# A change to a kernel

A Trainium2 kernel in Tile. Each change is traced through the code before it is run; then its result is given, and at the end why.

## The inputs

From the reference program:

~~~python
D_MODEL = 2048
BATCH = 1
SEQ = 1024
DEPTH = 1
DEC_BATCH = 1
DEC_SEQ = 32
PAST_LEN = 2048
CHUNK = 64
D_MIX = D_MODEL
W_GROUP = D_MIX // 4
W_A = W_GROUP
P_A = 64
H_A = W_A // P_A
N_A = 128
G_A = 2
K_A = 4
CONV_DIM_A = W_A + 2 * G_A * N_A
W_B = W_GROUP
D_B = 64
H_B = W_B // D_B
Q_BLOCK = 128
W_C = W_GROUP
H_C = 4
DH_C = W_C // H_C
K_C = 4
W_D = D_MIX - W_A - W_B - W_C
K_D = 31
SPLIT_SIZES = (W_A, CONV_DIM_A, H_A, W_B, W_B, W_B, W_B, W_C, W_C, H_C, H_C, W_D, W_D, W_D)
IN_COLS = sum(SPLIT_SIZES)
ALPHA = (2 * DEPTH) ** 0.25
BETA = (8 * DEPTH) ** -0.25
EPS = 1e-5
kernel_name = "hybrid_streaming_encoder_step"
~~~

The reference program's inputs, by name, type and shape:

~~~text
x_prompt: float32 [1, 1024, 2048]
x_sample: float32 [1, 32, 2048]
cache_k: float32 [1, 1, 2048, 8, 64]
cache_v: float32 [1, 1, 2048, 8, 64]
state_conv_a: float32 [1, 1, 3, 1024]
state_ssm: float32 [1, 1, 8, 64, 128]
state_conv_c: float32 [1, 1, 3, 512]
state_mlstm_c: float32 [1, 1, 4, 128, 128]
state_mlstm_n: float32 [1, 1, 4, 128]
state_mlstm_m: float32 [1, 1, 4]
state_conv_d: float32 [1, 1, 30, 512]
c_prompt: float32 [1, 2048]
c_sample: float32 [1, 2048]
w_mod: float32 [1, 2048, 6144]
b_mod: float32 [1, 6144]
w_in: float32 [1, 2048, 6160]
conv_a_w: float32 [1, 4, 1024]
conv_a_b: float32 [1, 1024]
dt_bias: float32 [1, 8]
a_log: float32 [1, 8]
d_skip: float32 [1, 8]
norm_a_w: float32 [1, 512]
conv_c_w: float32 [1, 4, 512]
conv_c_b: float32 [1, 512]
wq_c: float32 [1, 4, 128, 128]
wk_c: float32 [1, 4, 128, 128]
wv_c: float32 [1, 4, 128, 128]
ig_bias: float32 [1, 4]
fg_bias: float32 [1, 4]
norm_c_w: float32 [1, 512]
skip_c: float32 [1, 512]
conv_d_w: float32 [1, 31, 512]
conv_d_b: float32 [1, 512]
ln_d_g: float32 [1, 512]
ln_d_b: float32 [1, 512]
w_out: float32 [1, 2048, 2048]
ln_g: float32 [1, 2048]
ln_b: float32 [1, 2048]
~~~

## The kernel

This version passes the check below. Parts that the changes do not touch are left out, as marked.

~~~python
import concourse.bass as bass
import concourse.tile as tile
from concourse import mybir
from concourse._compat import with_exitstack
from concourse.masks import make_identity
F32 = mybir.dt.float32
F32R = mybir.dt.float32r
AF = mybir.ActivationFunctionType
ALU = mybir.AluOpType
PSUM = bass.MemoryType.PSUM
DRAM = bass.MemoryType.DRAM
P = 128
D = 2048
KD = D // P
SMP = 32
PAST = 2048
EPS = 1e-5
ALPHA = 2.0 ** 0.25
QSCALE = 0.125
KSCALE = 128.0 ** -0.5
CLAMP = 80.0
_CST = {}
# ... lines 23 to 31 left out
NCST = _n
T_ZA, T_XA, T_BA, T_CA = 0, 4, 8, 10
T_Q, T_K, T_V, T_G = 12, 16, 20, 24
T_XC, T_ZC = 28, 32
T_AD, T_BD, T_GD = 36, 40, 44
ORDER = (
# ... lines 38 to 47 left out
SLOT = 608
@with_exitstack
def step_kernel(ctx, tc, xp, xs, cst, wmss, wmg, bgate, win, wsm, wout, lng, lnb, ck, cv,
# ... lines 51 to 54 left out
    cp = ctx.enter_context(tc.tile_pool(name="cp", bufs=1))
    up = ctx.enter_context(tc.tile_pool(name="up", bufs=KD))
    wp = ctx.enter_context(tc.tile_pool(name="wp", bufs=3))
    io = ctx.enter_context(tc.tile_pool(name="io", bufs=20))
    wk = ctx.enter_context(tc.tile_pool(name="wk", bufs=13))
    sp = ctx.enter_context(tc.tile_pool(name="sp", bufs=2))
    dp = ctx.enter_context(tc.tile_pool(name="dp", bufs=1, space=DRAM))
    ps_ip = ctx.enter_context(tc.tile_pool(name="ps_ip", bufs=3, space=PSUM))
    ps_z = ctx.enter_context(tc.tile_pool(name="ps_z", bufs=2, space=PSUM))
    ps_s = ctx.enter_context(tc.tile_pool(name="ps_s", bufs=2, space=PSUM))
    ps_a = ctx.enter_context(tc.tile_pool(name="ps_a", bufs=1, space=PSUM))
    uid = [0]
    def nm(s):
        uid[0] += 1
        return f"{s}_{uid[0]}"
    def IO(s="io"):
        return io.tile([P, SLOT], F32, tag="io", name=nm(s))
    def WK(s="wk", shape=None):
        return wk.tile(shape or [P, SLOT], F32, tag="wk", name=nm(s))
    def ZT(s="z"):
        return ps_z.tile([P, 512], F32, tag="z", name=nm(s))
    def ST(s="s"):
        return ps_s.tile([P, 512], F32, tag="s", name=nm(s))
    def AT(s="a"):
        return ps_a.tile([P, 512], F32, tag="a", name=nm(s))
    def SM(w, s="sm", bufs=2, tag=None):
        return sp.tile([P, w], F32, tag=tag or f"sm_{s}", name=nm(s), bufs=bufs)
    def g4(ap, n):
        return ap.rearrange("p (a b) -> p a b", a=n)
    V = nc.vector
    A = nc.scalar
    G = nc.gpsimd
    T = nc.tensor
    cs = cp.tile([P, NCST], F32, name="cs")
    nc.sync.dma_start(cs, cst)
    def C(name, i=0, n=1):
        o, w = _CST[name]
        return cs[:, o + i:o + i + n]
    ident = cp.tile([P, P], F32, name="ident")
    make_identity(nc, ident)
    ones = cp.tile([P, P], F32, name="ones")
    G.memset(ones, 1.0)
    tri = cp.tile([P, P], F32, name="tri")
    G.affine_select(out=tri, in_=ones, pattern=[[1, P]], compare_op=ALU.is_ge, fill=0.0,
                    base=0, channel_multiplier=-1)
    eps = cp.tile([P, 1], F32, name="eps")
    G.memset(eps, EPS)
    mhalf = cp.tile([P, 1], F32, name="mhalf")
    G.memset(mhalf, -0.5)
    sel1 = cp.tile([P, 64], F32, name="sel1")
    sel2 = cp.tile([P, 64], F32, name="sel2")
    tmpsel = cp.tile([P, 64], F32, name="tmpsel")
    for sel, (s0, s1) in ((sel1, (0, 16)), (sel2, (32, 48))):
        G.affine_select(out=sel, in_=ones[:, :64], pattern=[[-1, 64]], compare_op=ALU.is_equal,
                        fill=0.0, base=-s0, channel_multiplier=1)
        G.affine_select(out=tmpsel, in_=ones[:, :64], pattern=[[-1, 64]], compare_op=ALU.is_equal,
                        fill=0.0, base=-s1, channel_multiplier=1)
        G.tensor_tensor(sel, sel, tmpsel, op=ALU.add)
    sgn = cp.tile([P, 1], F32, name="sgn")
    G.memset(sgn, 1.0)
    G.memset(sgn[32:64, :], -1.0)
    sbias = cp.tile([P, 1], F32, name="sbias")
    G.tensor_tensor(sbias, C("rb"), sgn, op=ALU.mult)
    mulc = cp.tile([P, 1], F32, name="mulc")
    A.activation(mulc, C("ral"), AF.Exp)
    V.tensor_scalar(mulc, mulc, -1.0, None, op0=ALU.mult)
    cT = g4(C("cT", 0, 32), KD)
    cpad = cp.tile([P, 2 * KD + 30], F32, name="cpad")
    V.memset(cpad[:, 2 * KD:], 0.0)
    V.tensor_copy(cpad[:, 0:2 * KD], C("cT", 0, 32))
    mhi = cp.tile([6, 1], F32, name="mhi")
    mlo = cp.tile([6, 1], F32, name="mlo")
    G.affine_select(out=mhi, in_=ones[0:6, 0:1], pattern=[[0, 1]], compare_op=ALU.is_ge, fill=0.0,
                    base=2, channel_multiplier=-1)
    V.tensor_scalar(mlo, mhi, -1.0, 1.0, op0=ALU.mult, op1=ALU.add)
    sel64 = cp.tile([P, 64], F32, name="sel64")
    G.tensor_tensor(sel64, ident[:, 0:64], ident[:, 64:128], op=ALU.add)
    shiftH = cp.tile([P, KD, 2], F32R, name="shiftH")
    shiftL = cp.tile([P, KD, 2], F32R, name="shiftL")
    biasT = cp.tile([P, 49, 2], F32, name="biasT")
    scale1 = cp.tile([P, KD, 2], F32, name="scale1")
    ca_car = cp.tile([P, 8, 3], F32, name="ca_car")
    cc_car = cp.tile([P, 4, 3], F32, name="cc_car")
    cd_car = cp.tile([P, 4, 30], F32, name="cd_car")
    cas_o = cp.tile([P, 8, 3], F32, name="cas_o")
    ccs_o = cp.tile([P, 4, 3], F32, name="ccs_o")
    cds_o = cp.tile([P, 4, 30], F32, name="cds_o")
    hstate = [cp.tile([P, 256], F32, name=f"hst{g}") for g in range(2)]
    cnst = [cp.tile([P, 130], F32, name=f"cn{h}") for h in range(4)]
    mcar = cp.tile([64, 1], F32, name="mcar")
    ksc = dp.tile([4, P, 512], F32, name="ksc")
    vsc = dp.tile([4, P, 512], F32, name="vsc")
    ysc = [dp.tile([KD, P, 544], F32, name=f"ysc{h}") for h in range(2)]
    gsc = dp.tile([2, D], F32, name="gsc")
    usc = dp.tile([KD, P, 512], F32, name="usc")
    gpk = [dp.tile([4, P, 544], F32, name=f"gpk{h}") for h in range(2)]
    def behind(ins, other):
        if other is not None:
            tc.add_manual_dep(ins.ins, other.ins.name, mybir.DependencyInfo(
                mybir.DependencyClass.NoSync, mybir.DependencyReason.DATA), reason="order")
        return ins
    inorder = tc.keep_in_program_order
    begun = [None]
    def mod_sum(o, kq, ws):
        for i in (3, 0, 1, 2):
            c0 = 2 * (4 * kq + i)
            yield T.matmul(o[32 * i:32 * i + 32], cpad[:, c0:c0 + 32], ws[i][:, 0:512], start=(kq == 0),
                           stop=(kq == 3), skip_group_check=True)
    def mod_group(g, part):
        o = ZT("mod")
        for kq in range(4):
            ws = []
            for i in range(4):
                wr = IO("wmr")
                nc.gpsimd.dma_start(wr[:, 0:512], wmss[g, 4 * kq + i, part])
                ws.append(wr)
                if i < 3:
                    yield 1
            with tc.high_priority():
                after = None
                for mm in mod_sum(o, kq, ws):
                    after = behind(mm, after)
            yield 1
        mod_columns(g, part, o, lambda i: i)
    def mod_columns(g, part, o, pin):
        pc = ST("modc")
        mr = WK("mr")
        V.tensor_copy(mr[:, 0:512], o)
        for j in range(4):
            pin(T.transpose(pc[:, j * P:(j + 1) * P], mr[:, j * P:(j + 1) * P], ident))
        cols = SM(8, "mods")
        V.tensor_reduce(g4(cols, 4), pc.rearrange("p (j i t) -> p j t i", j=4, i=4)[:, :, 0:2, :],
                        axis=mybir.AxisListType.X, op=ALU.add)
        ks = slice(4 * g, 4 * g + 4)
        if part == 1:
            V.scalar_tensor_tensor(scale1[:, ks, :], g4(cols, 4), 1.0,
                                   C("bmod", 16 + 4 * g, 4).to_broadcast([P, 4, 2]), op0=ALU.add, op1=ALU.add)
        else:
            sh = SM(8, "shf")
            V.tensor_tensor(g4(sh, 4), g4(cols, 4), C("bmod", 4 * g, 4).to_broadcast([P, 4, 2]), op=ALU.add)
            V.tensor_copy(shiftH[:, ks, :], g4(sh, 4))
            V.tensor_tensor(shiftL[:, ks, :], g4(sh, 4), shiftH[:, ks, :].bitcast(F32), op=ALU.subtract)
            for k in range(4 * g, 4 * g + 4):
                shift_columns(0, k)
    def load_norm(src, rows, keep):
        tiles = []
        for q in range(4):
            if keep and q < 3:
                t = up.tile([P, 546], F32, tag=("uh", "ul")[(len(keep) + q) % 2], name=nm("x"))
            else:
                t = WK("x")
            d = nc.sync.dma_start(t[:rows, 0:512], src[:, q * 512:(q + 1) * 512])
            if keep:
                inorder(d)
            tiles.append(t)
        st = SM(24, "bst", 3)
        for q in range(4):
            V.bn_stats(st[:rows, q * 6:(q + 1) * 6], tiles[q][:rows, 0:512])
        mv = SM(2, "bmv", 10)
        V.bn_aggr(mv[:rows], st[:rows])
        rs = SM(1, "brs", 10)
        A.activation(rs[:rows], mv[:rows, 1:2], AF.Sqrt, bias=eps[:rows])
        V.reciprocal(rs[:rows], rs[:rows])
        if keep:
            nb = SM(1, "bnb", 3)
            V.scalar_tensor_tensor(nb[:rows], mv[:rows, 0:1], -1.0, rs[:rows], op0=ALU.mult, op1=ALU.mult)
            for q in range(4):
                x = tiles[q][:rows, 0:512]
                if q % 2:
                    V.tensor_scalar(x, x, rs[:rows], nb[:rows], op0=ALU.mult, op1=ALU.add)
                else:
                    A.activation(x, x, AF.Identity, bias=nb[:rows], scale=rs[:rows])
        return tiles, mv, rs
    U = {}
    def new_u(h, k):
        U[h, k] = (up.tile([P, 546], F32R, tag="uh", name=nm("uh")), up.tile([P, 546], F32R, tag="ul", name=nm("ul")))
        return U[h, k]
    def shift_columns(h, k):
        uh, ul = U[h, k]
        G.tensor_copy(uh[:, 0:2], shiftH[:, k, :].bitcast(F32))
        G.tensor_copy(ul[:, 0:2], shiftL[:, k, :].bitcast(F32))
    def turn_x(xts, k):
        q, o = divmod(k, 4)
        xT = up.tile([P, 546], F32, tag=("uh", "ul")[k % 2], name=nm("xT")) if k < KD - 1 else IO("xT")
        pt = ST("xt")
        for t in range(4):
            inorder(T.transpose(pt[:, t * P:(t + 1) * P], xts[t][0][q][:, o * P:(o + 1) * P], ident))
# ... lines 242 to 249 left out
    def build_u0(xT, k):
        uh, ul = new_u(0, k)
        x, h = xT[:, 0:512], uh[:, 2:514]
        A.activation(h, x, AF.Copy, scale=scale1[:, k, 0:1])
        x2, h2 = xT[:, 512:544], uh[:, 514:546]
        A.activation(x2, x2, AF.Copy, scale=scale1[:, k, 1:2])
        G.tensor_copy(h2, x2)
        return (V.scalar_tensor_tensor(ul[:, 2:514], x, scale1[:, k, 0:1], h.bitcast(F32), op0=ALU.mult, op1=ALU.subtract),
                G.tensor_tensor(ul[:, 514:546], x2, h2.bitcast(F32), op=ALU.subtract))
    def prepare_u1(sts, k):
# ... lines 260 to 264 left out
        yield 1
        pt = ST("xt")
        for t in range(4):
            T.transpose(pt[:, t * P:(t + 1) * P], x4[:, t, :], ident)
# ... lines 269 to 271 left out
    def build_u1(k):
        with tc.high_priority():
            uf = WK("uf")
            nc.sync.dma_start(uf[:, 0:512], usc[k])
            uh, ul = new_u(1, k)
            A.copy(uh[:, 2:514], uf[:, 0:512])
            V.tensor_tensor(ul[:, 2:514], uf[:, 0:512], uh[:, 2:514].bitcast(F32), op=ALU.subtract)
            shift_columns(1, k)
    def split_w(src, shape, pool=None):
        wr = wp.tile(shape, F32, tag="wr", name=nm("wr"), bufs=2)
        nc.sync.dma_start(wr, src)
        p, th, tl = (pool, "io", "io") if pool else (wp, "wh", "wl")
        wh = p.tile(shape, F32R, tag=th, name=nm("wh"))
        wl = p.tile(shape, F32R, tag=tl, name=nm("wl"))
        A.copy(wh, wr)
        V.tensor_tensor(wl, wr, wh.bitcast(F32), op=ALU.subtract)
        return wh, wl, wr
    def spans(h, shift):
        if h == 0:
            return ((0, 0, 2, 274), (274, 272, 0, 272)) if shift else ((2, 0, 0, 272), (274, 272, 0, 272))
        return ((0, 0, 2, 258), (258, 256, 0, 256)) if shift else ((2, 0, 0, 512),)
    def col_tile(h, tid, shift=None):
        if shift is None:
            shift = h == 0
        src = win[tid]
        with tc.high_priority():
            w = [split_w(src[:, q * 1024:(q + 1) * 1024].rearrange("p (a b) -> p a b", a=8), [P, 8, P])
                 for q in range(2)]
        res = []
        sp_ = spans(h, shift)
        for i, (c0, t0, o, n) in enumerate(sp_):
            pt = ps_ip.tile([P, 512], F32, tag="ip", name=nm("ip"))
# ... lines 304 to 316 left out
    def evac(res, fn, tid, gap=0, base=0):
        with tc.high_priority():
            for pt, t0, n in res:
                m = min(n, 512 - t0)
                fn(base + t0, pt[:, 0:m], biasT[:, tid, 0:1])
                if n > m:
                    fn(base + 512 + gap, pt[:, m:n], biasT[:, tid, 1:2])
    def act_to(dst, func):
        def fn(o, p, b):
            A.activation(dst[:, o:o + p.shape[1]], p, func, bias=b)
        return fn
    def dve_to(dst):
        def fn(o, p, b):
            V.tensor_scalar(dst[:, o:o + p.shape[1]], p, b, None, op0=ALU.add)
        return fn
    R = {}
    def narrow(h):
        w = 544 if h == 0 else 512
        wb, hi = [], []
        with tc.high_priority():
            for q in range(2):
                wr = wp.tile([P, 8, P], F32, tag="wr", name=nm("wr"), bufs=2)
                nc.sync.dma_start(wr, wsm[:, q * 1024:(q + 1) * 1024].rearrange("p (a b) -> p a b", a=8))
                b_ = wp.tile([P, 8, P], F32R, tag="wh", name=nm("wb"))
                h_ = wp.tile([P, 8, P], F32R, tag="wl", name=nm("whi"))
# ... lines 342 to 351 left out
        for c0, t0, o, n in spans(h, h == 0):
            pt = ps_ip.tile([P, 512], F32, tag="ip", name=nm("ipn"))
# ... lines 354 to 363 left out
        for c0, n in ((0, 512),) if h else ((0, 272), (272, 272)):
            p1 = ST("sel1")
            T.matmul(p1[0:64, 0:n], sel1, raw[:, c0:c0 + n], start=True, stop=True)
            A.activation(v[0:64, c0:c0 + n], p1[0:64, 0:n], AF.Identity, bias=sbias[0:64], scale=sgn[0:64])
            p2 = ST("sel2")
            T.matmul(p2[0:64, 0:n], sel2, raw[:, c0:c0 + n], start=True, stop=True)
            A.activation(irow[0:64, c0:c0 + n], p2[0:64, 0:n], AF.Identity, bias=C("rig")[0:64])
# ... lines 371 to 399 left out
        bm = sp.tile([64, 5, 130], F32, tag="bm", name=nm("bm"), bufs=1)
# ... lines 401 to 416 left out
        acd = dp.tile([8, 544], F32, name=f"acd{h}")
        bmd = dp.tile([4, nch, 130], F32, name=f"bmd{h}")
# ... lines 419 to 421 left out
        col = sp.tile([P, 5, 32], F32, tag="col", name=nm("col"), bufs=2)
        for c in range(nch):
            c0 = c * P
            n = P if c < 4 else SMP
            pc = ST("rt")
            T.transpose(pc[0:n, 0:64], acu[0:64, c0:c0 + n], ident[0:64, 0:64])
            T.transpose(pc[0:n, 64:128], v[0:64, c0:c0 + n], ident[0:64, 0:64])
# ... lines 429 to 434 left out
    mprev0 = cp.tile([64, 1], F32, name="mprev0")
    def conv_in(h, tap, car, st, j):
        t = IO("cin")
        if h == 0:
            V.memset(t[:, 0:tap - 1], 0.0)
            V.tensor_copy(t[:, tap - 1 + 512:2 * (tap - 1) + 512], st)
        else:
            V.tensor_copy(t[:, 0:tap - 1], car[:, j, :])
        return t
    def conv_run(h, t, tap, wname, j, bname):
        acc = IO("cv")
        n = 512 if h == 1 else 512 + tap - 1 + SMP
        V.tensor_scalar(acc[:, 0:n], t[:, 0:n], C(wname, j * tap), C(bname, j), op0=ALU.mult, op1=ALU.add)
        for i in range(1, tap):
            V.scalar_tensor_tensor(acc[:, 0:n], t[:, i:i + n], C(wname, j * tap + i), acc[:, 0:n],
                                   op0=ALU.mult, op1=ALU.add)
        return acc
    def conv_keep(h, t, tap, car, so, j):
        p = tap - 1
        G.tensor_copy(car[:, j, :], t[:, 512:512 + p])
        if h == 0:
            G.tensor_copy(so[:, j, :], t[:, 512 + p + SMP:512 + 2 * p + SMP])
    YA = {}
    def a_unit(h, g):
        tiles = {}
        for name, tid, j in (("B", T_BA + g, 4 + g), ("C", T_CA + g, 6 + g),
                             ("x0", T_XA + 2 * g, 2 * g), ("x1", T_XA + 2 * g + 1, 2 * g + 1)):
            res = yield from col_tile(h, tid)
            t = conv_in(h, 4, ca_car, C("sta", 3 * j, 3), j)
            evac(res, dve_to(t), tid, gap=3, base=3)
# ... lines 465 to 471 left out
        for j in range(2):
            res = yield from col_tile(h, T_ZA + 2 * g + j)
            zt = IO("za")
            evac(res, act_to(zt, AF.Silu), T_ZA + 2 * g + j, gap=3)
# ... lines 476 to 482 left out
        H = hstate[g]
        nch = 5 if h == 0 else 4
        def weights(c, n, cc):
# ... lines 486 to 492 left out
            A.activation(wss[0:n], wss[0:n], AF.Exp)
            px = ST("px")
            T.transpose(px[0:n, 0:128], tiles["x0"][:, cc], ident)
            T.transpose(px[0:n, 128:256], tiles["x1"][:, cc], ident)
# ... lines 497 to 502 left out
            bt = sp.tile([P, P], F32, tag="bt", name=nm("bt"))
            A.copy(bt[0:n], px[0:n, 256:384])
            pg = ST("pg")
            T.matmul(pg[0:n, 0:n], tiles["B"][:, cc], tiles["C"][:, cc], start=True, stop=True)
            gt = sp.tile([P, P], F32, tag="gt", name=nm("gt"))
            V.tensor_tensor(gt[0:n, 0:n], pg[0:n, 0:n], tri[0:n, 0:n], op=ALU.mult)
            L = WK("L", [P, 4, P])
# ... lines 510 to 521 left out
        def outputs(c, n, cc, L, xd, bt, el, ce):
            first = h == 0 and c == 0
            Hc = H
            if c == 4:
                Hc = sp.tile([P, 256], F32, tag="hs", name=nm("hs"), bufs=1)
                nc.sync.dma_start(Hc, ssmT[:, g * 256:(g + 1) * 256])
            py = ZT("py")
            for j in range(2):
                for st in range(1 if first else 2):
# ... lines 531 to 539 left out
            for j in range(2):
                V.scalar_tensor_tensor(yg[j][:, cc], tiles[f"x{j}"][:, cc], C("dsk", 2 * g + j),
                                       py[:, j * P:j * P + n], op0=ALU.mult, op1=ALU.add)
            pst = ST("pst")
            T.matmul(pst[:, 0:256], bt[0:n], xd[0:n, 1, :], start=True, stop=True)
            if first:
# ... lines 546 to 570 left out
    def rsq(dst, src, scale):
        A.activation(dst, src, AF.Sqrt, bias=eps, scale=scale)
        V.reciprocal(dst, dst)
    def add4(tiles, n):
        s = WK("sum")
        G.tensor_tensor(s[:, 0:n], tiles[0][:, 0:n], tiles[1][:, 0:n], op=ALU.add)
        G.tensor_tensor(s[:, 0:n], s[:, 0:n], tiles[2][:, 0:n], op=ALU.add)
        G.tensor_tensor(s[:, 0:n], s[:, 0:n], tiles[3][:, 0:n], op=ALU.add)
        return s
    def sum_channels(s, n):
        out = []
        for c0 in range(0, n, 512):
            m = min(512, n - c0)
            pt = ST("sum")
            T.matmul(pt[:, 0:m], ones, s[:, c0:c0 + m], start=True, stop=True)
            out.append((pt, c0, m))
        return out
    def put_y(h, row, t, gap):
        nc.sync.dma_start(ysc[h][row, :, 0:512], t[:, 0:512])
        if h == 0:
            nc.sync.dma_start(ysc[h][row, :, 512:544], t[:, 512 + gap:544 + gap])
# ... lines 592 to 625 left out
    SQ = {}
    def parts(t, name, n=512):
        th = io.tile([P, 512], F32R, tag="io", name=nm(name + "h"))
        tl = io.tile([P, 512], F32R, tag="io", name=nm(name + "l"))
        A.copy(th, t[:, 0:n])
        V.tensor_tensor(tl, t[:, 0:n], th.bitcast(F32), op=ALU.subtract)
        return th, tl
    def products(out, x, y, start, stop):
        T.matmul(out, x[0], y[0], start=start, stop=False)
        T.matmul(out, x[0], y[1], start=False, stop=False)
        T.matmul(out, x[1], y[0], start=False, stop=stop)
    def b_gate(p):
        res = yield from col_tile(0, T_G + p, False)
        keep_gate(p, res)
        yield 2
    def keep_gate(p, res):
        t = WK("graw")
        with tc.high_priority():
            for pt, t0, n in res:
                A.copy(t[:, t0:t0 + n], pt)
        nc.sync.dma_start(gpk[0][p], t[:, 0:544])
    def b_unit(h, p):
        n = 544 if h == 0 else 512
        tt = {}
        for name, tid in (("q", T_Q + p), ("k", T_K + p), ("v", T_V + p)):
            res = yield from col_tile(h, tid)
            t = IO(name)
            evac(res, act_to(t, AF.Identity) if name == "q" else dve_to(t), tid)
            tt[name] = t
            yield 2 if (h, name) == (0, "v") else 1
        if h == 1:
            res = yield from col_tile(h, T_G + p, True)
            gs = WK("g")
            evac(res, act_to(gs, AF.Silu), T_G + p)
            nc.sync.dma_start(gpk[1][p, :, 0:512], gs[:, 0:512])
            yield 2
        q, k, v = tt["q"], tt["k"], tt["v"]
        qs, ks_ = parts(q, "q"), parts(k, "k")
        nc.sync.dma_start(o_kp[p * P:(p + 1) * P, h * 512:(h + 1) * 512], k[:, 0:512])
        pv = ST("pv")
        for t in range(4):
            T.transpose(pv[:, t * P:(t + 1) * P], v[:, t * P:(t + 1) * P], ident)
# ... lines 668 to 672 left out
        if h == 0:
            nc.sync.dma_start(ksc[p], k[:, 0:512])
            nc.sync.dma_start(vsc[p], vt[:, 0:512])
            nc.sync.dma_start(o_ks[p * P:(p + 1) * P, :], k[:, 512:544])
            pv2 = ST("pv2")
            T.transpose(pv2[0:SMP, 0:P], v[:, 512:544], ident)
            vs = sp.tile([SMP, P], F32, tag="vs", name=nm("vs"), bufs=4)
# ... lines 680 to 684 left out
            qb = sp.tile([P, SMP], F32, tag="qb", name=nm("qb"), bufs=2)
            G.tensor_copy(qb, q[:, 512:544])
            ks = sp.tile([P, SMP], F32, tag="ks", name=nm("ks"), bufs=4)
# ... lines 688 to 696 left out
        def front(i, st, kk, m, dg):
            def diag(s, kp):
                b = slice(i * P, (i + 1) * P)
                G.affine_select(out=s[:, b], in_=s[:, b], pattern=[[-1, P]], compare_op=ALU.is_gt,
                                fill=0.0, base=0, channel_multiplier=1)
                G.affine_select(out=kp[:, b], in_=kp[:, b], pattern=[[-1, P]], compare_op=ALU.is_gt,
                                fill=1.0, base=0, channel_multiplier=1)
            w = []
            for j in range(2):
                d = slice(64 * j, 64 * j + 64)
                z = ZT("z")
                products(z[:, 0:max(m, 256)], [t[d, i * P:(i + 1) * P] for t in qs],
                         [t[d, 0:max(m, 256)] for t in kk], True, True)
# ... lines 710 to 712 left out
        def turned(w, m):
            wts = []
            for b0 in range(0, m // P, 2):
                nb = min(2, m // P - b0)
                c = slice(0, 2 * nb * P)
                pw = ST("wt")
                for b in range(nb):
                    for j in range(2):
# ... lines 721 to 758 left out
    def b_sample(gq):
# ... lines 760 to 762 left out
        def diag(s, kp):
            for b in range(4):
                r = slice(32 * b, 32 * b + 32)
                G.affine_select(out=s[r, 0:SMP], in_=s[r, 0:SMP], pattern=[[-1, SMP]], compare_op=ALU.is_gt,
                                fill=0.0, base=0, channel_multiplier=1)
                G.affine_select(out=kp[r, 0:SMP], in_=kp[r, 0:SMP], pattern=[[-1, SMP]], compare_op=ALU.is_gt,
                                fill=1.0, base=0, channel_multiplier=1)
        def back(blk, w, vc):
            pw = ST("wts")
            nb = 1 if blk == 4 else 4
            kn = SMP if blk == 4 else P
# ... lines 774 to 784 left out
        for blk in (4, 3, 2, 1, 0):
            n = SMP if blk == 4 else 512
            kc, vc = [], []
            if blk < 4:
# ... lines 789 to 792 left out
                for j in range(2):
# ... lines 794 to 797 left out
                    vc.append(t)
            z = ZT("zs")
            after = None
            for x in (2, 3, 0, 1):
                j, r = x // 2, slice(64 * (x % 2), 64 * (x % 2) + 64)
                rhs = prs[j][1][r, :] if blk == 4 else kc[j][r, 0:512]
                after = behind(T.matmul(z[32 * x:32 * x + 32, 0:n], prs[j][0][r, :], rhs,
                                        start=True, stop=True, skip_group_check=True), after)
            w, carry = stick(z[:, 0:n], P, n, diag if blk == 4 else None, carry)
# ... lines 807 to 811 left out
        ys = sp.tile([P, 64], F32, tag="ysb", name=nm("ysb"), bufs=1)
        V.tensor_copy(ys, pa[:, 0:64])
        pt = ST("yst")
        T.transpose(pt[0:64, 0:P], ys, ident)
        yt = sp.tile([64, P], F32, tag="ysc", name=nm("ysc"), bufs=1)
# ... lines 817 to 820 left out
    def c_unit(h, hd):
        n = 512 if h == 1 else 547
        res = yield from col_tile(h, T_XC + hd)
        xt = conv_in(h, 4, cc_car, C("stc", 3 * hd, 3), hd)
        evac(res, dve_to(xt), T_XC + hd, gap=3, base=3)
# ... lines 826 to 828 left out
        yield 1
        res = yield from col_tile(h, T_ZC + hd)
        zc = IO("zc")
        evac(res, act_to(zc, AF.Silu), T_ZC + hd, gap=3)
# ... lines 833 to 839 left out
        for s0, m in segs:
            pq = ZT("pq")
            T.matmul(pq[:, 0:m], wq[:, 0, :], xv[:, s0:s0 + m], start=True, stop=True)
            A.copy(qt[:, s0:s0 + m], pq[:, 0:m])
            pk = ZT("pk")
            T.matmul(pk[:, 0:m], wq[:, 1, :], xv[:, s0:s0 + m], start=True, stop=True)
            V.tensor_scalar(kt[:, s0:s0 + m], pk[:, 0:m], KSCALE, None, op0=ALU.mult)
        v1 = WK("v1", [P, 4, 130])
        G.memset(v1[:, :, 128:130], 1.0)
        pv = ST("pvc")
        for c in range(4):
            T.matmul(pv[:, c * P:(c + 1) * P], xt[:, 3 + c * P:3 + (c + 1) * P], wq[:, 2, :], start=True, stop=True)
# ... lines 852 to 855 left out
        if h == 0:
            v1s = sp.tile([SMP, 130], F32, tag="v1s", name=nm("v1s"), bufs=1)
            G.memset(v1s[:, 128:130], 1.0)
            pv2 = ST("pvc2")
            T.matmul(pv2[0:SMP, 0:P], xt[:, 518:550], wq[:, 2, :], start=True, stop=True)
            V.tensor_copy(v1s[:, 0:128], pv2[0:SMP, 0:P])
            bms = sp.tile([P, 1, 130], F32, tag="bms", name=nm("bms"), bufs=1)
# ... lines 863 to 866 left out
        def back(hn, o, L):
            ph = ST("ph")
            T.transpose(ph[:, 0:L], hn[0:L], ident[0:L, 0:L])
            A.copy(hT[:, o:o + L], ph[:, 0:L])
        todo = None
        for cf, nn, v1t, bmt in lists:
            L = P if cf < 4 else SMP
            t0 = 0 if cf < 4 else 515
            pS = ST("pS")
            for c in range(nn):
                cc = slice(t0 + c * P, t0 + c * P + L)
                T.matmul(pS[0:L, c * P:c * P + L], kt[:, cc], qt[:, cc], start=True, stop=True)
            W = WK("W", [P, 4, P])
# ... lines 880 to 894 left out
            else:
                G.tensor_tensor(qg[:, 0, 0:L], qt[:, t0:t0 + L], ge[:, 0, 0:L], op=ALU.mult)
            pk = ST("pkt")
            for c in range(nn):
                T.transpose(pk[0:L, c * P:(c + 1) * P], kt[:, t0 + c * P:t0 + c * P + L], ident)
# ... lines 900 to 905 left out
            if cf == 4:
                CN = sp.tile([P, 130], F32, tag="cns", name=nm("cns"), bufs=1)
                nc.sync.dma_start(CN[:, 0:128], mcT[:, hd * P:(hd + 1) * P])
                V.tensor_copy(CN[:, 128:129], C("mn", hd))
            else:
                CN = cnst[hd]
            yield 1
            for c in range(nn):
                first = h == 0 and cf + c == 0
                pn = ZT("pn")
                T.matmul(pn[0:L, 0:129], W[0:L, c, 0:L], v1t[0:L, c, 0:129] if cf < 4 else v1t[0:L, 0:129],
                         start=True, stop=first)
                if not first:
                    T.matmul(pn[0:L, 0:129], qg[:, c, 0:L], CN[:, 0:129], start=False, stop=True)
                pc = ST("pc")
                T.matmul(pc[:, 0:129], kw[0:L, c, :], v1t[0:L, c, 0:129] if cf < 4 else v1t[0:L, 0:129],
                         start=True, stop=True)
# ... lines 923 to 940 left out
                hn = sp.tile([P, P], F32, tag="hn", name=nm("hn"))
# ... lines 942 to 961 left out
    YD = {}
    def d_unit(h, j):
        res = yield from col_tile(h, T_BD + j)
        sb = IO("sb")
        evac(res, act_to(sb, AF.Sigmoid), T_BD + j, gap=30, base=30)
        yield 1
        res = yield from col_tile(h, T_AD + j)
        t = conv_in(h, 31, cd_car, C("std", 30 * j, 30), j)
        def mul(o, p, b):
            c = slice(o, o + p.shape[1])
            V.scalar_tensor_tensor(t[:, c], p, b, sb[:, c], op0=ALU.add, op1=ALU.mult)
# ... lines 973 to 984 left out
    def d_gate(h, j):
        res = yield from col_tile(h, T_GD + j)
        gd = IO("gd")
        evac(res, act_to(gd, AF.Silu), T_GD + j, gap=30)
        if h == 0:
            V.memset(gd[:, 512:542], 0.0)
        YD[h, j].append(gd)
        yield 2
# ... lines 993 to 998 left out
        for t, _ in tl:
# ... lines 1000 to 1003 left out
        for t, _ in tl:
# ... lines 1005 to 1019 left out
    def gate(b):
# ... lines 1021 to 1031 left out
        bg = WK("bg")
        pt = ST("pgate")
        after = None
        for j in range(2):
            r = slice(32 * j, 32 * j + 32)
            nc.sync.dma_start(bg[32 * j:32 * j + 1, 0:512], bgate[None, b * 512:(b + 1) * 512])
            after = behind(T.matmul(pt[r, :], ones[:, 0:32], acc[j][:, 0:512], start=True, stop=True,
                                    skip_group_check=True), after)
        gr = WK("gr")
# ... lines 1041 to 1044 left out
    Y, YS, OST, VAL = {}, {}, {}, {}
    def load_y(h, k):
# ... lines 1047 to 1056 left out
        yh = up.tile([P, 546], F32R, tag="uh", name=nm("yh"))
        yl = up.tile([P, 546], F32R, tag="ul", name=nm("yl"))
        A.copy(yh[:, 0:n], yf[:, 0:n])
        V.tensor_tensor(yl[:, 0:n], yf[:, 0:n], yh[:, 0:n].bitcast(F32), op=ALU.subtract)
        if h == 0:
            if k == 0:
                YS[0] = io.tile([P, KD, SMP], F32, tag="io", name=nm("ys2"))
            G.tensor_copy(YS[0][:, k, :], yf[:, 512:544])
        Y[h, k] = (yh, yl)
    def row_norm(st, m):
        mv = sp.tile([P, 2], F32, tag="omv", name=nm("omv"), bufs=5)
        V.bn_aggr(mv[0:m], st[0:m])
        rs = sp.tile([P, 2], F32, tag="ors", name=nm("ors"), bufs=5)
        A.activation(rs[0:m, 0:1], mv[0:m, 1:2], AF.Sqrt, bias=eps[0:m])
        V.reciprocal(rs[0:m, 0:1], rs[0:m, 0:1])
        V.scalar_tensor_tensor(rs[0:m, 1:2], mv[0:m, 0:1], -1.0, rs[0:m, 0:1], op0=ALU.mult, op1=ALU.mult)
        return rs
    def out_proj(h):
        for t in range(5 if h == 0 else 4):
            OST[h, t] = sp.tile([P, 24], F32, tag="ost", name=nm("ost"), bufs=9)
        blocks = [(b * 512, 512) for b in range(4)] if h == 0 else [
            (0, 512), (512, 512), (1024, 512), (1536, 256), (1792, 256)]
        for c0, w in blocks:
# ... lines 1080 to 1087 left out
            acc = [ps_ip.tile([P, 512], F32, tag="ip", name=nm("op")) for _ in range(3)] + [ZT("op")]
            if h == 0:
                accs = AT("ops")
            def weights(k0, n, pool=None):
                src = wout[b, k0 // 4, :, :].rearrange("p (a b) -> p a b", a=4)[:, k0 % 4:k0 % 4 + n, o:o + w]
                with tc.high_priority():
                    wh, wl, wr = split_w(src, [P, n, w], pool)
                    if h == 0:
                        sample(k0, wr)
                return [(k0 + i, wh[:, i, :], wl[:, i, :]) for i in range(n)]
            def sample(k0, wr):
                after = None
                for i in range(4):
                    k, x = k0 + i // 2, i % 2
                    mm = T.matmul(accs[32 * i:32 * i + 32, 0:256], YS[0][:, k, :], wr[:, i // 2, x * 256:(x + 1) * 256],
                                  start=(k0 == 0), stop=(k0 == KD - 2), skip_group_check=True)
                    after = behind(mm, after)
            def product(t, ws, first, last):
                c = slice(t * P, (t + 1) * P)
                for i, (k, wh, wl) in enumerate(ws):
                    yh, yl = Y[h, k]
                    T.matmul(acc[t][:, 0:w], yh[:, c], wh, start=(first and i == 0), stop=False)
                    T.matmul(acc[t][:, 0:w], yh[:, c], wl, start=False, stop=False)
                    T.matmul(acc[t][:, 0:w], yl[:, c], wh, start=False, stop=(last and i == len(ws) - 1))
            def load_x(m, xsrc, r0):
                xt = WK("xr")
                nc.sync.dma_start(xt[0:m, 0:w], xsrc[r0:r0 + m, c0:c0 + w])
                return xt
            def residual(t, m, xt, oin, g):
# ... lines 1117 to 1125 left out
                if h == 0:
                    nc.gpsimd.dma_start(rsc[t * P:t * P + m, c0:c0 + w], val)
                elif full:
                    (G if b == 3 and t < 3 else V).tensor_tensor(vt[:, 0:512], vt[:, 0:512], lg[:, 0:512],
# ... lines 1130 to 1141 left out
            nk = 1024 // w
            for kq in range(KD // nk):
                ws = weights(kq * nk, nk)
                for t in range(4):
                    product(t, ws, kq == 0, kq == KD // nk - 1)
                if h == 0 and b == 3:
                    for k, _, _ in ws:
                        load_y(1, k)
                if kq == KD // nk // 2:
                    xin = [load_x(P, xp, h * 512 + t * P) for t in range(4)]
                    if h == 0:
# ... lines 1153 to 1156 left out
            if h == 0:
                so = WK("so")
                A.copy(so[:, 0:256], accs[:, 0:256])
                pt = ST("pso")
                for x in range(2):
                    T.matmul(pt[0:SMP, x * 256:(x + 1) * 256], sel64[:, 32 * x:32 * x + 32], so[:, 0:256],
                             start=True, stop=True)
                residual(4, SMP, xin[4], pt[0:SMP, :], gb[1])
    def finish0():
        groups = [(t, P, o_yp, t * P) for t in range(4)] + [(4, SMP, o_ys, 0)]
        rss = [row_norm(OST[0, t], m) for t, m, _, _ in groups]
        yield 1
        for b in range(4):
            lg, lb = WK("lg"), WK("lb")
            nc.sync.dma_start(lg[:, 0:512], lng[None, b * 512:(b + 1) * 512].to_broadcast([P, 512]))
            nc.sync.dma_start(lb[:, 0:512], lnb[None, b * 512:(b + 1) * 512].to_broadcast([P, 512]))
            for (t, m, osrc, r0), rs in zip(groups, rss):
                vt = IO("val2")
                val = vt[0:m, 0:512]
                nc.sync.dma_start(val, rsc[t * P:t * P + m, b * 512:(b + 1) * 512])
                A.activation(val, val, AF.Identity, bias=rs[0:m, 1:2], scale=rs[0:m, 0:1])
                V.tensor_tensor(val, val, lg[0:m, 0:512], op=ALU.mult)
                V.tensor_tensor(val, val, lb[0:m, 0:512], op=ALU.add)
                nc.gpsimd.dma_start(osrc[r0:r0 + m, b * 512:(b + 1) * 512], val)
                yield 1
    GL = []
    def prepare1():
        for b in range(4):
            c = slice(b * 512, (b + 1) * 512)
            x = WK("lgb")
            nc.sync.dma_start(x[0:2, 0:512], lng[None, c].to_broadcast([2, 512]))
            nc.sync.dma_start(x[2:3, 0:512], lnb[None, c])
            nc.sync.dma_start(x[3:5, 0:512], lng[None, c].to_broadcast([2, 512]))
            nc.sync.dma_start(x[5:6, 0:512], lnb[None, c])
            hi = wk.tile([P, SLOT], F32R, tag="wk", name=nm("ghi"))
            A.copy(hi[0:6, 0:512], x[0:6, 0:512])
            V.tensor_tensor(x[0:6, 0:512], x[0:6, 0:512], hi[0:6, 0:512].bitcast(F32), op=ALU.subtract)
            V.tensor_scalar(x[0:6, 0:512], x[0:6, 0:512], mlo[0:6], None, op0=ALU.mult)
            V.scalar_tensor_tensor(hi[0:6, 0:512], hi[0:6, 0:512].bitcast(F32), mhi[0:6], x[0:6, 0:512],
                                   op0=ALU.mult, op1=ALU.add)
            GL.append(hi)
    def finish1(t):
        rs = row_norm(OST[1, t], P)
        m2 = sp.tile([P, 6], F32, tag="m2", name=nm("m2"), bufs=2)
        mh = sp.tile([P, 1], F32R, tag="mh", name=nm("mh"), bufs=2)
        G.memset(m2, 1.0)
        A.copy(mh, rs[:, 1:2])
        m23 = g4(m2, 2)
        V.tensor_copy(m23[:, :, 0], mh.bitcast(F32).to_broadcast([P, 2]))
        V.tensor_tensor(m23[:, :, 1], rs[:, 1:2].to_broadcast([P, 2]), mh.bitcast(F32).to_broadcast([P, 2]),
                        op=ALU.subtract)
        pt = ST("pm2")
        T.transpose(pt[0:6, 0:P], m2, ident)
        m2t = sp.tile([6, P], F32R, tag="m2t", name=nm("m2t"), bufs=2)
        A.copy(m2t, pt[0:6, 0:P])
        for b in range(4):
            pf = AT("pf") if b % 2 else ST("pf")
            T.matmul(pf, m2t, GL[b][0:6, 0:512], start=True, stop=True)
            val = VAL[1, t, b][:, 0:512]
            V.scalar_tensor_tensor(val, val, rs[:, 0:1], pf, op0=ALU.mult, op1=ALU.add)
            nc.sync.dma_start(o_yp[512 + t * P:512 + (t + 1) * P, b * 512:(b + 1) * 512], val)
    rsc = dp.tile([5 * P, D], F32, name="rsc")
    def startup():
        xts = [load_norm(xp[t * P:(t + 1) * P, :], P, "ab"[:1 + t % 2]) for t in range(4)]
        xts.append(load_norm(xs, SMP, "a"))
        w = [[], []]
        sp_ = spans(0, False)
        acc = [[ps_ip.tile([P, 512], F32, tag="ip", name=nm("ip")) for _ in range(2)],
               [ps_ip.tile([P, 512], F32, tag="ip", name=nm("ip")), ZT("ip")]]
        def load_weights(x, q):
            src = win[T_G + x][:, q * 1024:(q + 1) * 1024].rearrange("p (a b) -> p a b", a=8)
            wr = wp.tile([P, 8, P], F32, tag="wr", name=nm("wr"), bufs=2)
            inorder(nc.sync.dma_start(wr, src))
            if (x, q) != (1, 1):
                wh = wp.tile([P, 8, P], F32R, tag="wh", name=nm("wh"))
                wl = wp.tile([P, 8, P], F32R, tag="wl", name=nm("wl"))
                A.copy(wh, wr)
                V.tensor_tensor(wl, wr, wh.bitcast(F32), op=ALU.subtract)
                w[x].extend((wh[:, i, :], wl[:, i, :]) for i in range(8))
                return
            for c in range(2):
                wh = io.tile([P, 4, P], F32R, tag="io", name=nm("wh"))
                wl = io.tile([P, 4, P], F32R, tag="io", name=nm("wl"))
                A.copy(wh, wr[:, 4 * c:4 * c + 4, :])
                V.tensor_tensor(wl, wr[:, 4 * c:4 * c + 4, :], wh.bitcast(F32), op=ALU.subtract)
                w[x].extend((wh[:, i, :], wl[:, i, :]) for i in range(4))
        def quads(g):
            ws = []
            for kk in range(KD):
                wr = IO("wmr")
                begun[0] = inorder(nc.sync.dma_start(wr[:, 0:512], wmss[g, kk, 1]))
                ws.append(wr)
            if g < 2:
                load_weights(0, g)
                load_weights(1, g)
            o = ZT("mod")
            for kq in range(4):
                for mm in mod_sum(o, kq, ws[4 * kq:4 * kq + 4]):
                    inorder(mm)
                yield o
        def part(x, i, g):
            c0, t0, _, n = sp_[i]
            for k in range(4 * g, 4 * g + 4):
                uh, ul = U[0, k]
                wh, wl = w[x][k]
                o = acc[x][i][:, 0:n]
                inorder(T.matmul(o, wh, uh[:, c0:c0 + n], start=(k == 0), stop=False))
                inorder(T.matmul(o, wh, ul[:, c0:c0 + n], start=False, stop=False))
                inorder(T.matmul(o, wl, uh[:, c0:c0 + n], start=False, stop=(k == KD - 1)))
        def parts_of(g):
            for x in range(2):
                for i in range(2):
                    part(x, i, g)
                    yield 1
        xT = []
        def turn(n):
            for _ in range(n):
                xT.append(turn_x(xts, len(xT)))
        m = quads(0)
        for n in (2, 2, 2, 0):
            o = next(m)
            turn(n)
        mod_columns(0, 1, o, inorder)
        for g in range(4):
            for k in range(4 * g, 4 * g + 4):
                begun[1:] = build_u0(xT[k], k)
            m = quads(g + 1) if g < 3 else iter(())
            p = parts_of(g)
            for i in range(4):
                o = next(m, None)
                if g < 2:
                    turn(1)
                if i != 2:
                    next(p)
            if g < 3:
                mod_columns(g + 1, 1, o, inorder)
            if g < 2:
                turn(1)
            next(p)
        for x in range(2):
            keep_gate(x, [(acc[x][i][:, 0:n], t0, n) for i, (_, t0, _, n) in enumerate(sp_)])
    startup()
    for i in begun:
        ctx.enter_context(tc.issue_after(i.ins))
    sts1 = []
    def small_states():
        nc.sync.dma_start(o_cas.rearrange("(j p) t -> p j t", p=P), cas_o)
        nc.sync.dma_start(o_ccs.rearrange("(j p) t -> p j t", p=P), ccs_o)
        nc.sync.dma_start(o_cds.rearrange("(j p) t -> p j t", p=P), cds_o)
    ticks = []
    def tick():
        while ticks:
            try:
                next(ticks[0])
                return
            except StopIteration:
                ticks.pop(0)
    def prep():
        todo = None
        for k in range(KD):
            g = prepare_u1(sts1, k)
            next(g)
            if todo:
                next(todo, None)
            todo = g
            yield 1
        next(todo, None)
    def stage1(g):
        for v in g:
            yield
            if v == 2:
                return
    def chain(*gs):
        for g in gs:
            yield from g
    def stage_n(g, n):
        for _ in range(n):
            yield next(g)
    def weave(mains, others, rate=2):
        total = sum(n for _, n in mains)
        done = 0
        at = [0] * len(others)
        for g, _ in mains:
            for _ in g:
                done += 1
                if done % rate == 0:
                    tick()
                for x, (o, n) in enumerate(others):
                    while at[x] * total < done * n:
                        at[x] += 1
                        next(o, None)
        for o, _ in others:
            for _ in o:
                pass
    prev = []
    for h in range(2):
        B = [b_unit(h, p) for p in range(4)]
        Cu = [c_unit(h, p) for p in range(4)]
        Au = [a_unit(h, p) for p in range(2)]
        Du = [d_unit(h, p) for p in range(4)]
        if h == 1:
            for k in range(KD):
                build_u1(k)
        if h == 0:
            weave([(stage1(b_gate(p)), 2) for p in range(2, 4)], [(chain(*[mod_group(g, 0) for g in range(4)]), 64)])
        units = {"A": (Au, 12), "B": (B, 6 if h == 0 else 8), "C": (Cu, 4), "D": (Du, 4),
                 "G": ([d_gate(h, i) for i in range(4)], 2)}
        follow = {"A": (Au, 6 - h), "B": (B, 6 + 4 * h), "C": (Cu, 9 - 2 * h), "D": (Du, 11),
                  "d": ([d_finish(h)], 8)}
        if h == 0:
            follow["s"] = [b_sample(g) for g in range(2)], 5
        for n, (mains, others) in enumerate(ORDER):
            weave([(stage1(units[m[0]][0][int(m[1])]), units[m[0]][1]) for m in mains.split()],
                  [(follow[m[0]][0][int(m[1:] or 0)], follow[m[0]][1]) for m in others.split() if m[0] in follow]
                  + (prev if n == 0 else []))
            if n == 0:
                if h == 0:
                    sts1.extend(load_norm(xp[512 + t * P:512 + (t + 1) * P, :], P, "") for t in range(4))
                    ticks.append(prep())
                    ticks.extend(gate(b) for b in range(4))
                narrow(h)
        prev = [(chain(Au[1], a_finish(h)), 8 - h)]
        if h == 0:
            small_states()
    while ticks:
        tick()
    nc.sync.dma_start(o_cap.rearrange("(j p) t -> p j t", p=P), ca_car)
    nc.sync.dma_start(o_ccp.rearrange("(j p) t -> p j t", p=P), cc_car)
    nc.sync.dma_start(o_cdp.rearrange("(j p) t -> p j t", p=P), cd_car)
    for k in range(KD):
        load_y(0, k)
    weave([(out_proj(0), 32)], [(g, 4 * n) for g, n in prev])
    op1 = out_proj(1)
    weave([(stage_n(op1, 24), 24)], [(finish0(), 22)])
    prepare1()
    weave([(op1, 8)], [])
_OUTS = [
    (1024, 2048), (32, 2048),
    (512, 1024), (1024, 512), (1024, 3), (128, 512), (512, 3), (128, 512), (128, 4), (4, 1), (512, 30),
    (512, 32), (32, 512), (1024, 3), (128, 512), (512, 3), (128, 512), (128, 4), (4, 1), (512, 30),
]
def _layout(i):
    import numpy as np
    f = lambda n: np.ascontiguousarray(np.asarray(i[n]))
    ch = lambda a: a.reshape(-1, P).T
    taps = lambda a: a.T.reshape(-1, P, a.shape[0]).transpose(1, 0, 2).reshape(P, -1)
    def rows(parts):
        r = np.zeros((P, 1), np.float32)
        for r0, a in parts:
            r[r0:r0 + a.size, 0] = a.reshape(-1)
        return r
    c = np.stack([f("c_prompt")[0], f("c_sample")[0]])
    cst = np.concatenate([
        ch(f("b_mod")[0]), taps(f("conv_a_w")[0]), ch(f("conv_a_b")[0]), taps(f("conv_c_w")[0]),
        ch(f("conv_c_b")[0]), taps(f("conv_d_w")[0]), ch(f("conv_d_b")[0]),
        ch(np.repeat(f("d_skip")[0], 64)), ch(f("norm_a_w")[0]), ch(f("norm_c_w")[0]), ch(f("skip_c")[0]),
        ch(f("ln_d_g")[0]), ch(f("ln_d_b")[0]),
        taps(f("state_conv_a")[0, 0]), taps(f("state_conv_c")[0, 0]), taps(f("state_conv_d")[0, 0]),
        f("state_mlstm_n")[0, 0].T, c.reshape(2, KD, P).transpose(2, 1, 0).reshape(P, 32),
        rows([(0, f("dt_bias")[0]), (32, f("fg_bias")[0])]), rows([(32, f("ig_bias")[0])]),
        rows([(0, f("a_log")[0])]), rows([(32, f("state_mlstm_m")[0, 0])]),
    ], axis=1)
    assert cst.shape == (P, NCST)
    wm = f("w_mod")[0]
    ss = wm[:, :2 * D].reshape(KD, P, 2, 4, 512).transpose(3, 0, 2, 1, 4)
# ... lines 1422 to 1437 left out
    d = [
        ("xp", f("x_prompt")[0]), ("xs", f("x_sample")[0]), ("cst", cst), ("wmss", ss), ("wmg", wg),
        ("bgate", f("b_mod")[0, 2 * D:]), ("win", win), ("wsm", wsm), ("wout", wo), ("lng", f("ln_g")[0]),
        ("lnb", f("ln_b")[0]), ("ck", ck), ("cv", cv), ("ssmT", ssmT), ("mcT", mcT), ("wqkv", wqkv),
    ]
    return [(n, np.ascontiguousarray(a)) for n, a in d]
def _unlayout(r):
    import numpy as np
    def group(y, k, v, ca, ssm, cc, mc, mn, mm, cd, L):
        return (
            k.T.reshape(1, 1, L, 8, 64), v.reshape(1, 1, L, 8, 64), ca.T.reshape(1, 1, 3, 1024),
            ssm.T.reshape(1, 1, 8, 64, 128), cc.T.reshape(1, 1, 3, 512),
            mc.reshape(P, 4, P).transpose(1, 2, 0).reshape(1, 1, 4, P, P), mn.T.reshape(1, 1, 4, P),
            mm.reshape(1, 1, 4), cd.T.reshape(1, 1, 30, 512),
        )
    out = (r[0].reshape(1, 1024, 2048), r[1].reshape(1, 32, 2048)) + group(None, *r[2:11], 1024) + group(
        None, *r[11:20], 32)
    return tuple(np.ascontiguousarray(a) for a in out)
def kernel(**inputs):
    import concourse.bacc as _bacc
    from concourse.bass_utils import run_bass_kernel_spmd as _run
    nc = _bacc.Bacc("TRN2", target_bir_lowering=False, num_devices=1)
    arrays, args = {}, []
    for name, a in _layout(inputs):
        arrays[f"in_{name}_dram"] = a
        args.append(nc.dram_tensor(f"in_{name}_dram", a.shape, mybir.dt.from_np(a.dtype), kind="ExternalInput").ap())
    for n, shape in enumerate(_OUTS):
        args.append(nc.dram_tensor(f"out_{n}_dram", shape, F32, kind="ExternalOutput").ap())
# ... lines 1466 to 1470 left out
~~~

## The check

Each version is built for the chip and then run in the instruction-level simulator with its race detector on. The run must end, and the outputs must be finite and agree with the reference within bounds. A version can fail by a data race, a semaphore race, a deadlock, NaN or inf, wrong values, a read of memory that it has not written, or a refusal by the build. The simulator fills memory that was never written with NaN and refuses most reads of bytes that still belong to an earlier tile. Tile gives a tile its slot at its first write; tiles of one tag take their slots in the order in which the code first writes them, while other ready work may be reordered; a deadlock over slots is found when the kernel is built. The race detector takes semaphore waits and drains, with what follows from them, as order. Queue order serves between TensorE's matmuls and transposes, except in the row-tile case below; on another engine it does not order a compute instruction's write after an earlier compute instruction's read, whatever the distance. It also counts as data races, when nothing orders them, two engines on one PSUM bank and 32-partition quadrant, reads included; two matmuls from different row tiles of one tiling mode into one bank and quadrant; and two Pool instructions in which different Q7 cores both read or both write the same 16 partitions, the cores being counted from each operand's start partition. A wait on an engine's compute instruction covers its earlier compute instructions. Most reads of SBUF or PSUM bytes last written under another tensor's name are refused, padding included.

## Change 1, to the kernel above

~~~diff
--- before.py
+++ after.py
@@ -154,6 +154,7 @@
                 mybir.DependencyClass.NoSync, mybir.DependencyReason.DATA), reason="order")
         return ins
     inorder = tc.keep_in_program_order
+    hold = [None]
     begun = [None]
     def mod_sum(o, kq, ws):
         for i in (3, 0, 1, 2):
@@ -166,7 +167,7 @@
             ws = []
             for i in range(4):
                 wr = IO("wmr")
-                nc.gpsimd.dma_start(wr[:, 0:512], wmss[g, 4 * kq + i, part])
+                behind(nc.gpsimd.dma_start(wr[:, 0:512], wmss[g, 4 * kq + i, part]), hold[0])
                 ws.append(wr)
                 if i < 3:
                     yield 1
@@ -1216,6 +1217,9 @@
             V.scalar_tensor_tensor(val, val, rs[:, 0:1], pf, op0=ALU.mult, op1=ALU.add)
             nc.sync.dma_start(o_yp[512 + t * P:512 + (t + 1) * P, b * 512:(b + 1) * 512], val)
     rsc = dp.tile([5 * P, D], F32, name="rsc")
+    def chain(*gs):
+        for g in gs:
+            yield from g
     def startup():
         xts = [load_norm(xp[t * P:(t + 1) * P, :], P, "ab"[:1 + t % 2]) for t in range(4)]
         xts.append(load_norm(xs, SMP, "a"))
@@ -1280,6 +1284,10 @@
         for g in range(4):
             for k in range(4 * g, 4 * g + 4):
                 begun[1:] = build_u0(xT[k], k)
+            if g == 2:
+                hold[0] = begun[2]
+                for _ in range(12):
+                    next(shift)
             m = quads(g + 1) if g < 3 else iter(())
             p = parts_of(g)
             for i in range(4):
@@ -1295,7 +1303,9 @@
             next(p)
         for x in range(2):
             keep_gate(x, [(acc[x][i][:, 0:n], t0, n) for i, (_, t0, _, n) in enumerate(sp_)])
+    shift = chain(*[mod_group(g, 0) for g in range(4)])
     startup()
+    hold[0] = None
     for i in begun:
         ctx.enter_context(tc.issue_after(i.ins))
     sts1 = []
@@ -1326,9 +1336,6 @@
             yield
             if v == 2:
                 return
-    def chain(*gs):
-        for g in gs:
-            yield from g
     def stage_n(g, n):
         for _ in range(n):
             yield next(g)
@@ -1358,7 +1365,7 @@
             for k in range(KD):
                 build_u1(k)
         if h == 0:
-            weave([(stage1(b_gate(p)), 2) for p in range(2, 4)], [(chain(*[mod_group(g, 0) for g in range(4)]), 64)])
+            weave([(stage1(b_gate(p)), 2) for p in range(2, 4)], [(shift, 52)])
         units = {"A": (Au, 12), "B": (B, 6 if h == 0 else 8), "C": (Cu, 4), "D": (Du, 4),
                  "G": ([d_gate(h, i) for i in range(4)], 2)}
         follow = {"A": (Au, 6 - h), "B": (B, 6 + 4 * h), "C": (Cu, 9 - 2 * h), "D": (Du, 11),
~~~

### Trace

1. The hunks in order.
 - `hold = [None]`: a Python cell.
 - `mod_group` loads: each gpsimd DMA into an `io` tile gets a NoSync edge behind `hold[0]`, if that is set.
 - `chain` moves above `startup`; its body is unchanged.
 - `startup`, at `g == 2`: `hold[0] = begun[2]`, then twelve `next(shift)` before `quads(3)`. Touches tag `io` (20 slots) and tag `z` (2 PSUM slots).
 - `shift` is built before `startup()`; `hold[0]` is reset after it.
 - The old `chain` is removed.
 - `weave` takes `(shift, 52)` in place of a fresh chain with 64.

2. Names and counts. `startup` reads `shift` as a closure variable, assigned before `startup()` is called. `mod_group` yields three times per `kq` inside the load loop and once after the matmuls, so 4 × 4 = 16 per group and 64 over four groups. Twelve steps end after the matmuls of kq 0, 1 and 2 of group 0, and 64 − 12 = 52 matches the new constant.

3. The edge. `begun[1:] = build_u0(xT[k], k)` stores the Vector result at 1 and the gpsimd `G.tensor_tensor` at 2. At g = 2 the last k is 11, whose scale comes from `quads(2)`, already traced. The held DMA is also on gpsimd, and this edge points backwards to earlier work, already traced, so it closes no cycle by itself.

4. New data. The loads write `wr[:, 0:512]`, and `mod_sum` reads `ws[i][:, 0:512]`. `cpad` is filled before. `shift_columns(0, k)` runs only in `mod_columns`, which the twelve steps do not reach, and by then U[0, 0..15] all exist. No unwritten byte arises here.

5. Tag `z`, `bufs=2`, by first write.
 - `quads(0)`'s `o` is first, read out by `mod_columns(0, 1, ...)`.
 - `quads(1)`'s `o` is next.
 - `acc[1][1]`, the `ZT("ip")`, is first written by `part(1, 1, 0)` at the last `next(p)` of g = 0. It accumulates through `stop=(k == KD - 1)` and is read by `keep_gate(1, ...)` after g = 3. One slot is held throughout.
 - `quads(2)`'s `o` uses the other slot during g = 1 and is copied out by `mod_columns(2, 1, ...)`.
 - New at g = 2: `mod_group(0, 0)`'s `o` takes that slot at the kq 0 matmuls.
 - `quads(3)`'s `o` is next.

 Can `quads(3)` get a slot?

6. First holder, `acc[1][1]`. Its release needs `keep_gate`, which needs `part(1, 1, 3)`, which reads `U[0, 12..15]`. `build_u0(xT[12], 12)` reads `scale1[:, 12, 0:1]`, which `mod_columns(3, 1, o, inorder)` writes from `quads(3)`'s `o`. So this holder waits for `quads(3)` itself.

7. Second holder, the shift `o`. Its release needs `V.tensor_copy(mr[:, 0:512], o)`, traced only after the four kq 3 loads and matmuls, which the code places in the `weave` after `startup`. Could the scheduler pull those forward while `quads(3)` waits? They need `io` slots, and tiles of one tag are first written in code order, so `quads(3)`'s sixteen `IO("wmr")` come before them.

8. `io` occupancy at that point. `load_weights(1, 1)` made four `io` tiles (two `wh`, two `wl`) for k = 8..15, needed by `part(1, ·, 3)`. `xT` for k = 15 is `IO("xT")`, read by `build_u0(xT[15], 15)`; turns total 6 + 5 + 5 = 16, so it exists by the end of g = 1. Part of `turn_x` is left out, but the printed allocation and reader suffice. The twelve shift loads are freed by their matmuls, leaving 20 − 5 = 15 slots for sixteen `quads(3)` loads. The sixteenth waits for a matmul of `quads(3)`. Even without `xT`, 4 + 16 = 20 leaves none for the kq 3 loads. Reordering cannot rescue them.

9. The cycle is closed: the `quads(3)` matmul waits for a `z` slot; the shift `o` waits for kq 3 loads; those wait for `io` slots behind `quads(3)`'s loads; those are freed by `quads(3)` matmuls. The alternative slot, `acc[1][1]`, waits for `quads(3)` too. Before the change, `shift` began after `keep_gate` in the code, so only `acc[1][1]` and one `mod` tile were live at once.

10. Remaining place: the moved matmuls keep the `behind` chain from `mod_group` and the same operands, with four 32-partition column positions in one bank, so no new operand form appears.

11. Forecast: the slot cycle depends on allocation order alone and holds on every schedule. Nothing else found precedes it, so the build should report a deadlock over slots, with tag `z` at `quads(3)`.

Verdict before the run: it deadlocks (chance of passing: 4 in 100).

### Result

The version deadlocked.

~~~text
DeadlockException: Deadlock detected!
Tile mod_220_893 (needed by I-894, InstMatmult from kernel.py::162) is waiting for a slot of tag 'z' of pool 'ps_z' (bufs=2); all of that tag's slots are held by ip_44_278, mod_191_824.
Tile wmr_219_891 (needed by I-892, InstDMACopy from kernel.py::1251) is waiting for a slot of tag 'io' of pool 'io' (bufs=20); all of that tag's slots are held by wh_117_478, wh_119_482, wl_118_479, wl_120_483, wmr_204_861, wmr_205_863, wmr_206_865, wmr_207_867, wmr_208_869, wmr_209_871, wmr_210_873, wmr_211_875, wmr_212_877, wmr_213_879, wmr_214_881, wmr_215_883, wmr_216_885, wmr_217_887, wmr_218_889, xT_180_774.
If the tiles on a line above must be live at the same time, raise bufs= for their tag or give some of them another tag.
  line 1473, in kernel: with tile.TileContext(nc) as tc:
~~~

## Trying a fix

Step 9 found this cycle: `mod_220_893` waits for `z`, held by `ip_44_278` and shift tile `mod_191_824`; `wmr_219_891` waits for `io`. Twelve steps leave that shift sum open. The repair must trace its last loads and `mod_columns` copy before `quads(3)`, which takes seventeen steps.

~~~diff
--- before.py
+++ after.py
@@ -1287,5 +1287,5 @@
             if g == 2:
                 hold[0] = begun[2]
-                for _ in range(12):
+                for _ in range(17):
                     next(shift)
             m = quads(g + 1) if g < 3 else iter(())
@@ -1366,5 +1366,5 @@
                 build_u1(k)
         if h == 0:
-            weave([(stage1(b_gate(p)), 2) for p in range(2, 4)], [(shift, 52)])
+            weave([(stage1(b_gate(p)), 2) for p in range(2, 4)], [(shift, 47)])
         units = {"A": (Au, 12), "B": (B, 6 if h == 0 else 8), "C": (Cu, 4), "D": (Du, 4),
                  "G": ([d_gate(h, i) for i in range(4)], 2)}
~~~

Step 17 copies the shift tile out, freeing its `z` slot without `quads(3)`, and issues one load of group 1. That load makes six `io` tiles held, leaving 14 for `quads(3)`: enough for kq 0, whose matmuls free four. `shift_columns` touches U[0, 0..3], which exist, in columns 0:2 that `part` does not read. 47 steps remain. The risk is an unseen slot order or race from the earlier `mod_columns`. Chance of passing: 86 in 100.

The patched version passed the check.

The pass confirms that group 0's shift tile leaves tag `z` in time and that `io` has slots enough, as the arithmetic says; the patched version was not run on a chip. It cures the fault, carries the change further, and gives up one `io` slot to a group 1 load across `quads(3)`. "The repair must trace" is too strong: stopping after three steps, before the first shift matmul, would also keep `z` free, untested.

## Why change 1 failed

The deciding rule is Tile's: a tile takes its slot at its first write, and tiles of one tag are first written in the order in which the code writes them. Before the change every shift group was traced after `keep_gate`, so no unfinished shift sum stood in tag `z` while a later `quads` still had to run.

On a chip. The build stops while the instructions are being ordered, so no program exists and nothing reaches a chip.

The trace in hindsight. The forecast was right, and by the true cause. Steps 5 to 9 decided it, and the message bears out step 8's count. One clause of step 8 is false: of the four weight tiles only the pair for k = 12..15 waits for `part(1, ·, 3)`. The pair for k = 8..11 is last read by `part(1, ·, 2)`, whose matmuls `inorder` keeps behind the first of `quads(3)`, so all four are still held at that point. Even with that pair gone, 2 + 1 + 16 = 19 would leave one slot, and kq 3 needs four, so the verdict stands. Step 8 touched the partly left-out `turn_x`, but rested on its printed allocation; `xT_180_774` among the holders settles that doubt. Step 4 argued that the twelve steps do not reach `mod_columns`. The patched version does reach it at g = 2, when only `U[0, 0..11]` exist, and passes because group 0 touches `U[0, 0..3]`. No second fault showed.

To carry over. When a multi-step accumulation is started early and left unfinished across another phase, list every holder of its PSUM tag at that point and ask whether each one's release depends on the next tile of that tag. Do the same for the load tag that its remaining steps need.
